# A change to a kernel

A Trainium2 kernel in raw Bass. Each change is traced through the code before it is run; then its result is given, and at the end why.

## The inputs

From the reference program:

~~~python
D_MODEL = 1024
BATCH = 1
SEQ = 256
DEPTH = 2
N_A_LAYERS = DEPTH // 2
N_B_LAYERS = DEPTH - N_A_LAYERS
N_DENSE = (DEPTH + 1) // 2
N_MOE = DEPTH // 2
D_RNN = D_MODEL
RNN_BLOCKS = 8
RNN_BLOCK_W = D_RNN // RNN_BLOCKS
CONV_W = 4
LRU_C = 8.0
HEAD_DIM = 64
N_Q_HEADS = D_MODEL // HEAD_DIM
N_KV_HEADS = 4
GROUP = N_Q_HEADS // N_KV_HEADS
WINDOW = 128
BLOCK = 128
ROPE_THETA = 10000.0
D_FF = 3 * D_MODEL
N_EXPERTS = 8
TOP_K = 2
D_FF_EXPERT = 7 * D_MODEL // 2
EPS = 1e-6
F32 = jnp.float32
kernel_name = "hybrid_rglru_yoco_swa_sink_moe"
~~~

The reference program's inputs, by name, type and shape:

~~~text
x: float32 [1, 256, 1024]
c: float32 [1, 1024]
positions: int32 [1, 256]
ada_w: float32 [2, 1024, 6144]
ada_b: float32 [2, 6144]
mix_norm: float32 [2, 1024]
ffn_norm: float32 [2, 1024]
a_w_in: float32 [1, 1024, 2048]
a_conv_w: float32 [1, 4, 1024]
a_conv_b: float32 [1, 1024]
a_gx_w: float32 [1, 8, 128, 128]
a_gx_b: float32 [1, 1024]
a_ga_w: float32 [1, 8, 128, 128]
a_ga_b: float32 [1, 1024]
a_lambda: float32 [1, 1024]
a_w_out: float32 [1, 1024, 1024]
kv_norm: float32 [1024]
kv_ada_w: float32 [1024, 2048]
kv_ada_b: float32 [2048]
w_kv: float32 [1024, 512]
k_norm: float32 [64]
b_w_q: float32 [1, 1024, 1024]
b_q_norm: float32 [1, 64]
b_sinks: float32 [1, 16]
b_w_o: float32 [1, 1024, 1024]
f_w_gu: float32 [1, 1024, 6144]
f_w_down: float32 [1, 3072, 1024]
m_router: float32 [1, 1024, 8]
m_w_gu: float32 [1, 8, 1024, 7168]
m_w_down: float32 [1, 8, 3584, 1024]
~~~

## The kernel

This version passes the check below. Parts that the changes do not touch are left out, as marked.

~~~python
import math
from contextlib import ExitStack
import concourse.bass as bass
from concourse import mybir
F32 = mybir.dt.float32
I32 = mybir.dt.int32
F32R = mybir.dt.float32r
BF16 = mybir.dt.bfloat16
ALU = mybir.AluOpType
ACT = mybir.ActivationFunctionType
AX = mybir.AxisListType
P = 128
D = 1024
SEQ = 256
KC = D // P
# ... lines 16 to 44 left out
def build(nc, x, c, positions, inv_freq, ada_w, ada_b, mix_norm, ffn_norm, a_w_in, a_conv_w, a_conv_b,
# ... lines 46 to 48 left out
    with ctx:
# ... lines 50 to 55 left out
        A = sb("A", [P, KC, SEQ])
# ... lines 57 to 65 left out
        ident = sb("ident", [P, P])
        ones = sb("ones", [P, P])
        mean_w = sb("mean_w", [P, P])
        before = sb("before", [P, P])
# ... lines 70 to 103 left out
        with ExitStack() as region:
            def shared(name, shape, dt=F32):
                return region.enter_context(nc.sbuf_tensor(name, shape, dt))
            H = shared("H", [P, KC, SEQ])
# ... lines 108 to 135 left out
        ada_acc = lambda v: (H[:, 2 * (v - 26):2 * (v - 26) + 2, :].rearrange("p k n -> p (k n)") if v >= 26 else
# ... lines 137 to 189 left out
        x_new = sem("x_new")
# ... lines 191 to 193 left out
        xn_done = sem("xn_done")
        h_done = sem("h_done")
        tap_done = sem("tap_done")
        h_more = sem("h_more")
# ... lines 198 to 239 left out
        ht_tp = sem("ht_tp")
        ht_done = sem("ht_done")
# ... lines 242 to 343 left out
        def ada_summed_by(t):
            return [v for n, (p, _) in enumerate(dense_steps) for v, k in ada_ops_beside(n)
                    if k == KC - 1 and dense_pair_time(n) == t]
        def ada_events():
            sum_at, turn_at = {}, {}
            for t in range(PAIRS_DENSE):
                n = dense_steps.index((t, 3))
                for i, v in enumerate(ada_summed_by(t)):
# ... lines 352 to 359 left out
        def ada_unit(v):
            w, v0 = (ada_w[0], 0) if v < 12 else (kv_ada_w, 12) if v < 16 else (ada_w[1], 16)
            unit(("ada", v), cols_of(w, (v - v0) * UC), ada_used(v))
# ... lines 363 to 404 left out
        for n, (kind, e, t, h) in enumerate(moe_units):
# ... lines 406 to 412 left out
        for i, (kind, _, t, h) in enumerate(job_units):
# ... lines 414 to 451 left out
        rows_bank = lambda i: bank[(6, 7, 0, 1)[i]]
# ... lines 453 to 465 left out
        def _(sp):
# ... lines 467 to 470 left out
            for u, parts in enumerate(units):
# ... lines 472 to 485 left out
            def job(j, e, blk=0):
                gu = m_w_gu[0][bass.ds(e, 1)].rearrange("o r n -> (o r) n")
                down = m_w_down[0][bass.ds(e, 1)].rearrange("o r n -> (o r) n")
                for i, (kind, _, t, h) in enumerate(job_units):
# ... lines 490 to 502 left out
        def _(pool):
# ... lines 504 to 512 left out
            do(nc.gpsimd.affine_select(out=ident[:, :], in_=ones[:, :], compare_op=ALU.is_equal, fill=0.0, base=0,
# ... lines 514 to 517 left out
            for i, (sign, op) in enumerate(((1, ALU.is_ge), (-1, ALU.is_gt), (1, ALU.is_ge))):
# ... lines 519 to 556 left out
        def _(act):
# ... lines 558 to 574 left out
            def norm(q, affines, chunks=KC):
                table(ACT.Sqrt)
                for i in range(4):
                    act.wait_ge(x_new, 4 * q + i + 1)
# ... lines 579 to 603 left out
            for k in range(KC):
                act.wait_ge(xn_done, k // 2 + 1)
                act.wait_ge(mod_ready, 1)
                then(nc.scalar.activation(H[:, k, :], A[:, k, :], ACT.Identity, scale=aff[:, k:k + 1],
# ... lines 608 to 657 left out
            def dense_hi(n):
                t, part = dense_steps[n]
                if part == 0 or (part == 4 and t % 2 == 0):
                    slot, at = full_at[name_of[("gu", t) if part == 0 else ("down", t // 2)]]
                    act.wait_ge(ring_full[slot], at)
# ... lines 663 to 673 left out
            for n, (t, part) in enumerate(dense_steps):
                if n >= WB:
                    dense_hi(n)
                for v, at in ada_sum_at_step.items():
                    if at + WB == n:
                        ada_copy(v)
                m = t - 1 if part < 4 else t
                if (part == 0 and t) or (m == PAIRS_DENSE - 1 and part == 4):
                    act.wait_ge(dense_used, dense_steps.index((m, 3)) + 1)
                    after(act, gl_ready, m)
                    for i in range(2):
                        nc.scalar.activation(silu[:, i, :], bank[i][:, 0:SEQ], ACT.Silu).then_inc(silu_done, 1)
                if (part == 1 and t) or (m == PAIRS_DENSE - 1 and part == 4):
                    act.wait_ge(hid_done, m + 1)
                    nc.scalar.activation(gh[:, m % 2, :, :], silu[:, :, :], ACT.Copy).then_inc(gh_ready, 1)
            for v in range(10, 10 + ADA_IN_DENSE):
                if ada_sum_at_step.get(v, DSTEPS) + WB >= DSTEPS:
                    ada_copy(v)
            ra = Signal(rope_a)
            act.wait_ge(rope_d, 1)
            then(nc.scalar.activation(sin2[:, :, 32:64], ang[:, :, :], ACT.Sin), ra)
            then(nc.scalar.activation(turn[:, :, :], ang[:, :, :], ACT.Abs), ra)
            then(nc.scalar.activation(cos2[:, :, 0:32], turn[:, :, :], ACT.Sin, scale=-1.0, bias=half_pi[:, 0:1]), ra)
            norm(2, [(H, 16, 48), (C, 24, 64)])
            qs, rq, qk = Signal(qsq_done), Signal(rq_done), Signal(qkT_done)
            def squares(T):
                w = 256 if T < 2 else UC
                a = T
                act.wait_ge(acc_full[a % 2], a // 2 + 1)
                if T == 1:
                    ada_copy(25)
                if T >= 2:
                    act.wait_ge(ss_done, T - 1)
                then(nc.scalar.activation(sqb[:, T % 2, 0:w], bank[a % 2][:, 0:w], ACT.Square), qs)
            def roots(T):
                nh = 4 if T < 2 else 8
                act.wait_ge(ss_done, T + 1)
                then(nc.scalar.activation(ssq[:, T % 2, 0:nh], ssq[:, T % 2, 0:nh], ACT.Sqrt, scale=1.0 / HD,
                                          bias=eps[:, 0:1]), rq)
            def copy_T(T):
                act.wait_ge(qk_tp, T + 1)
                dst = kT if T < 2 else B
                c0, n = (0, T) if T < 2 else (4 * ((T - 2) // 2), T % 2)
                then(nc.scalar.activation(dst[:, c0:c0 + 4, n * P:(n + 1) * P],
                                          turned_bank[:, :].rearrange("p (a n) -> p a n", a=4), ACT.Copy), qk)
            for T in range(4):
                squares(T)
                roots(T)
                if T in (1, 2):
                    copy_T(T - 1)
            copy_T(2)
            copy_T(3)
            squares(4)
            roots(4)
            ex, pt = Signal(exp_done), Signal(pT_evac)
            def exps(p):
                act.wait_ge(nm_done, p + 1)
                for j in range(2):
                    h = 2 * p + j
                    nc.scalar.activation(Pb[p % 3][:, j, 0:P], Pb[p % 3][:, j, 0:P], ACT.Exp, bias=nm[:, h, 0:1],
                                         accum_out=sm[:, h, 0:1])
                    nc.scalar.activation(Pb[p % 3][:, j, P:3 * P], Pb[p % 3][:, j, P:3 * P], ACT.Exp,
                                         bias=nm[:, h, 1:2], accum_out=sm[:, h, 1:2])
                act.wait_ge(es_set, p + 1)
                then(nc.scalar.activation(es[:, 2 * p:2 * p + 2, :], es[:, 2 * p:2 * p + 2, :], ACT.Exp), ex)
            def copy_p(p):
                act.wait_ge(pT_mm, p + 1)
                if p >= 2:
                    act.wait_ge(pv_mm, p - 1)
                then(nc.scalar.activation(PT[:, 2 * (p % 2):2 * (p % 2) + 2, :], psum[:, 4:6, 0:3 * P], ACT.Copy), pt)
            exps(0)
            copy_T(4)
            for p in range(NH // 2):
                if p + 1 < NH // 2:
                    exps(p + 1)
                copy_p(p)
                if p == 0:
                    squares(5)
                    roots(5)
                if p == 1:
                    copy_T(5)
# ... lines 755 to 762 stand in the diff
            then(nc.scalar.activation(rts[:, 4, :], rts[:, 3, :], ACT.Exp), Signal(rt_a))
            act.dma_start(h_rows.ap().rearrange("(b p) n -> p b n", p=P), htok[:, :, :]).then_inc(h_stored, 16)
            def take(b, signal, at):
                act.wait_ge(signal, at)
                for i in range(2):
                    nc.scalar.activation(xe[:, b, 4 * i:4 * i + 4, :],
                                         bank[6 + i][:, 0:4 * CAP].rearrange("p (k s) -> p k s", k=4),
                                         ACT.Copy).then_inc(xe_ready, 1)
            def xrow_out(n):
                act.wait_ge(xrow_tp, n + 1)
                row = (y, xg)[n]
                for i in range(2):
                    ins = nc.scalar.activation(row[:, 512 * i:512 * i + 512], bank[6 + i][:, :], ACT.Copy)
                    ins.then_inc(xrow_done, 1)
                act.wait_ge(xrow_done, 2 * n + 2)
                act.dma_start(out[0][n * P:(n + 1) * P, :], row[:, :]).then_inc(out_set, 16)
            def g2_out():
                act.wait_ge(g2_mm, 1)
                for i in range(2):
                    nc.scalar.activation(g2row[:, 512 * i:512 * i + 512], bank[6 + i][:, :],
                                         ACT.Copy).then_inc(g2_done, 1)
            def silu_of(t, q, g_end):
                act.wait_ge(unit_used, g_end)
                after(act, hs_ready, q)
                if t < SUPERS - 1:
                    nc.scalar.activation(sg[:, :], gate_banks[:, 0:768], ACT.Silu).then_inc(silu_ready, 1)
                else:
                    nc.scalar.activation(sg[0:CAP, 0:512], gate_banks[0:CAP, 0:512], ACT.Silu).then_inc(silu_ready, 1)
                    for b in range(TBLKS):
                        nc.scalar.activation(up_tail[TB * b:TB * b + TB, :], gate_banks[96:128, 256 * b:256 * b + 256],
                                             ACT.Copy).then_inc(up_moved, 1)
            def hidden_out(t, q):
                act.wait_ge(hT_mm, q + 1)
                if t < SUPERS - 1:
                    nc.scalar.activation(hT[:, :, :], side_banks[:, 0:768].rearrange("p (i s) -> p i s", s=P),
                                         ACT.Copy).then_inc(hT_ready, 1)
                else:
                    nc.scalar.activation(hT_tail[:, :, :], side_banks[:, 0:4 * CAP].rearrange("p (i s) -> p i s", s=CAP),
                                         ACT.Copy).then_inc(hT_ready, 1)
            def last_quarter(b, signal):
                return nc.scalar.activation(y[TB * b:TB * b + TB, 768:1024], y_banks[96:128, 256 * b:256 * b + 256],
                                            ACT.Copy).then_inc(signal, 1)
            def y_out(e):
                act.wait_ge(unit_used, used_up_to(moe_units, "d", e, SUPERS - 1))
                if e:
                    act.wait_ge(y_added, 16 * e)
                else:
                    act.wait_ge(out_set, 16 * NB)
                for b in range(TBLKS):
                    last_quarter(b, y_moved)
            take(0, xg_mm, 1)
            for n, (kind, e, t, h) in enumerate(moe_units):
                q = SUPERS * e + t
                if h < halves(kind, t) - 1:
                    if kind == "g" and t == 1 and e:
                        y_out(e - 1)
                    continue
                if kind == "g":
                    if q:
                        hidden_out((t - 1) % SUPERS, q - 1)
                    silu_of(t, q, n + 1)
                elif kind == "u" and e == 0 and 1 <= t <= NB:
                    xrow_out(t - 1)
                elif kind == "d" and (e, t) == (0, 1):
                    g2_out()
                elif kind == "d" and t == SUPERS - 2 and e + 1 < E:
                    take((e + 1) % 2, xg_tp, e + 1)
                elif kind == "d" and (e, t) == (E - 1, SUPERS - 2):
                    hidden_out(SUPERS - 1, SUPERS * E - 1)
            y_out(E - 1)
            def job(j, e, blk=0):
                take(0, xg_mm, j + (2 - E))
                for n, (kind, _, t, h) in enumerate(job_units):
                    if h < halves(kind, t) - 1:
                        continue
                    if kind == "g":
                        if t:
                            hidden_out(t - 1, j * SUPERS + (t - 1))
                        silu_of(t, j * SUPERS + t, j * UNITS + (n + 1))
                    elif kind == "d" and t == SUPERS - 2:
# ... lines 843 to 852 left out
        def _(dve):
# ... lines 854 to 861 left out
            xs = Signal(x_new)
# ... lines 863 to 876 left out
            def ada_chunk(v, k):
                slot, at = full_at[name_of[("ada", v)]]
                w = ring[slot][:, 0:KC * UC].rearrange("p (k n) -> p k n", k=KC)[:, k, :]
                if k == 0:
                    if v >= 4:
                        dve.wait_ge(ada_mm, v - 3)
                    dve.wait_ge(ring_full[slot], at)
# ... lines 884 to 887 left out
            def ada(v):
                dve.wait_ge(ada_mm, v + 1)
                total = ada_bank(v)[:, 0:4]
                if v in TURNED:
                    total = bank[2 + v % 2][:, P:2 * P].rearrange("p (j m) -> p j m", m=32)[:, :, 0]
                then(v_.tensor_tensor(mod[:, 4 * v:4 * v + 4], total, cols[:, 4 * v:4 * v + 4], ALU.add), ad)
                if v == 3:
                    affine(0, 8, CA_MIX, mr)
                elif v == 5:
                    gate(0, 16)
                elif v == 9:
                    affine(8, 32, CB_FFN, mr)
                elif v == 11:
                    gate(1, 40)
                elif v == 15:
                    affine(16, 56, CB_KVN)
                elif v == 19:
                    affine(24, 72, CA_MIX + 8, mr)
                elif v == 21:
                    gate(2, 80)
                elif v == 25:
                    affine(32, 96, CB_FFN + 8, mr)
                elif v == 27:
                    gate(3, 104)
            xn, hm = Signal(xn_done), Signal(h_more)
# ... lines 913 to 923 left out
            for v in range(ADA_ROWS):
                ada(v)
# ... lines 926 to 968 left out
            ada(4)
# ... lines 970 to 975 left out
            ada(5)
# ... lines 977 to 1001 left out
            ada(6)
            ada_chunks(8, 4)
            ada(7)
            ada_chunks(9)
            ada(8)
            for k in range(KC):
# ... lines 1008 to 1010 left out
                if k == 1:
                    ada(9)
# ... lines 1013 to 1031 left out
            for n, (t, part) in enumerate(dense_steps):
# ... lines 1033 to 1046 left out
                for v, at in ada_turn_at_step.items():
                    if at + WB + 1 == n:
                        ada(v)
                for v, k in ada_ops_beside(n):
                    ada_chunk(v, k)
            for v in range(10, 10 + ADA_IN_DENSE):
                if ada_turn_at_step.get(v, DSTEPS) + WB + 1 >= DSTEPS:
                    ada(v)
# ... lines 1055 to 1102 left out
            for T in range(4):
                qk(T)
                if T == 1:
                    ada(25)
# ... lines 1107 to 1156 left out
            for k in range(KC // 2, KC):
                then(v_.tensor_scalar(H[:, k, :], A[:, k, :], aff[:, 32 + k:33 + k], mod[:, 88 + k:89 + k],
                                      ALU.mult, ALU.add), hm)
            dve.wait_ge(ada_mm, 28)
            for v in (26, 27):
                ada(v)
            R = lambda i: rt[:, i, :, 0:E]
# ... lines 1164 to 1239 left out
            for n, (kind, e, t, h) in enumerate(moe_units):
# ... lines 1241 to 1248 left out
            def job(j, e, blk=0):
# ... lines 1250 to 1255 left out
                for n, (kind, _, t, h) in enumerate(job_units):
# ... lines 1257 to 1270 left out
            def then_x(ins, at):
                ins.then_inc(orow_mul, 1)
                dve.wait_ge(orow_mul, at)
            more_jobs(dve, job)
        @block.tensor
        def _(pe):
            mm = nc.tensor.matmul
            def transposed(dst, src, i=ident):
                return nc.tensor.transpose(dst, src, i)
            half_ones = ones[:, :].bitcast(BF16)[:, None, :].to_broadcast([P, 2, 2 * P])
            def keep_clock(b, times):
                for _ in range(times):
                    mm(b, ident[:, :].bitcast(BF16)[:, 0:P], half_ones, start=True, stop=True)
# ... lines 1284 to 1286 left out
            transposed(bank[5][:, 0:P], pa_rows[:, :], ident[:, :])
            transposed(bank[5][:, P:P + NB_ROWS], pb_rows[0:NB_ROWS, :], ident[0:NB_ROWS, 0:NB_ROWS]).then_inc(par_tp, 1)
            pe.wait_ge(x_in, 16)
            for i in range(4):
                for a in range(2):
                    for n in range(NB):
                        last = transposed(bank[(0, 1, 6, 7)[i]][:, (2 * a + n) * P:(2 * a + n + 1) * P],
                                          xin[:, n, (2 * i + a) * P:(2 * i + a + 1) * P], ident[:, :])
                last.then_inc(x_tp, 1)
            def arrived(name):
                s, at = full_at[name_of[name]]
                pe.wait_ge(ring_full[s], at)
# ... lines 1299 to 1315 left out
            def ada_as_row(v):
                w = columns(("ada", v))
# ... lines 1318 to 1321 left out
            def ada(v):
                if v >= 2:
                    pe.wait_ge(ada_done, v - 1)
                if v < ADA_ROWS:
                    pe.wait_ge(row_done, v + 1)
                else:
                    pe.wait_ge(ada_sum, ada_sum_at(v))
                for i in range(UC // P):
                    last = mm(ada_bank(v)[:, i:i + 1], ada_acc(v)[:, i * P:(i + 1) * P], ones[:, 0:1],
                              start=True, stop=True)
                last.then_inc(ada_mm, 1)
# ... lines 1333 to 1339 left out
            def ada_turn(v):
                pe.wait_ge(ada_rowed, v - 9)
                transposed(bank[2 + v % 2][:, P:2 * P], sums[:, :], ident[:, :]).then_inc(ada_mm, 1)
# ... lines 1343 to 1346 left out
            ada(0)
            ada_as_row(1)
            keep_clock(bank[5][:, :], 4)
            ada(1)
# ... lines 1351 to 1354 left out
            ada(2)
# ... lines 1356 to 1359 left out
            ada(3)
            keep_clock(bank[5][:, :], 4)
            def in_products(T, k, a, **how):
                w = columns(("in", T // 2))
                i = 2 * (T % 2) + a
                return mm(side_bank(T % 4)[:, SEQ * a:SEQ * a + SEQ], w[:, k, i * P:(i + 1) * P], H[:, k, :], **how)
# ... lines 1366 to 1400 left out
            ada(4)
# ... lines 1402 to 1407 left out
            ada(5)
# ... lines 1409 to 1413 left out
            ada(6)
# ... lines 1415 to 1417 left out
            for k in range(KC - 2):
# ... lines 1419 to 1421 left out
                if k > 2:
                    ada(k + 4)
# ... lines 1424 to 1438 left out
            for n, (t, part) in enumerate(dense_steps):
# ... lines 1440 to 1460 left out
                for v, at in ada_turn_at_step.items():
                    if at == n:
                        ada_turn(v)
                for v, at in ada_sum_at_step.items():
                    if at == n:
# ... lines 1466 to 1476 left out
            for n in range(NB):
                T, b = acc_bank()
                for k in range(KC):
                    if n == 0:
                        pe.wait_ge(h_done, 8 + k + 1)
                    last = mm(b[:, :], H[:, k, n * P:(n + 1) * P], w_kv_[:, k, :], start=k == 0, stop=k == KC - 1)
                last.then_inc(acc_full[T % 2], 1)
            def to_T(T):
# ... lines 1485 to 1487 left out
                for i in range(4):
                    src = (kdup[:, T, :, :, :].rearrange("p h t d -> p (h t d)") if T < 2 else qw[:, T % 2, :])
                    last = transposed(turned_bank[:, i * P:(i + 1) * P], src[:, i * P:(i + 1) * P], ident[:, :])
# ... lines 1491 to 1496 left out
                    last = mm(bank[T % 2][:, :], C[:, k, n * P:(n + 1) * P], w[:, k, :], start=k == 0, stop=k == KC - 1)
                if k == KC - 1:
                    last.then_inc(acc_full[T % 2], 1)
            def scores(p):
                if p:
                    pe.wait_ge(sc_evac, p)
                pe.wait_ge(qkT_done, 4 if p < NH // 4 else 6)
                g = 2 * p // (NH // NKV)
                for j in range(2):
                    lo = HD * j
                    mm(score_bank(j)[:, 0:P], B[lo:lo + HD, p, 0:P], kT[lo:lo + HD, g, 0:P], start=True, stop=True)
                for j in range(2):
                    lo = HD * j
                    last = mm(score_bank(j)[:, P:3 * P], B[lo:lo + HD, p, P:2 * P], kT[lo:lo + HD, g, :], start=True,
                              stop=True)
                last.then_inc(sc_mm, 1)
            def probs_T(p):
                pe.wait_ge(pn_done, p + 1)
                if p:
                    pe.wait_ge(pT_evac, p)
                for j in range(2):
                    for i in range(3):
                        last = transposed(bank[4 + j][:, i * P:(i + 1) * P], Pb[p % 3][:, j, i * P:(i + 1) * P],
                                          ident[:, :])
                last.then_inc(pT_mm, 1)
            def values(p):
                pe.wait_ge(pT_evac, p + 1)
                if p:
                    pe.wait_ge(o_evac, p)
                g = 2 * p // (NH // NKV)
                v0, v1 = vt[:, 0, g * HD:(g + 1) * HD], vt[:, 1, g * HD:(g + 1) * HD]
                for j in range(2):
                    o = heads_bank[HD * j:HD * j + HD, :]
                    p_ = PT[:, 2 * (p % 2) + j, :]
                    mm(o[:, 0:P], v0, p_[:, 0:P], start=True, stop=True)
                    mm(o[:, P:2 * P], v0, p_[:, P:2 * P], start=True, stop=False)
                    last = mm(o[:, P:2 * P], v1, p_[:, 2 * P:3 * P], start=False, stop=True)
                last.then_inc(pv_mm, 1)
            def o_products(k, blocks):
                pe.wait_ge(o_evac, k + 1)
                for a in blocks:
                    w = columns(("o", a // 4))
                    last = mm(o_half(a), w[:, k, (a % 4) * P:(a % 4 + 1) * P], A[:, k, :],
                              start=k == 0 and a % 2 == 0, stop=k == KC - 1, skip_group_check=True)
                    if k == KC - 1 and a % 2:
                        last.then_inc(o_full, 1)
            for T in range(2, 4):
                acc_bank()
                q_products(T, range(KC))
                if T == 2:
                    ada_turn(25)
                to_T(T - 2)
            acc_bank()
            q_products(4, range(6))
            to_T(2)
            to_T(3)
            q_products(4, range(6, KC))
            acc_bank()
            q_products(5, range(1))
            scores(0)
            q_products(5, range(1, 4))
            scores(1)
            q_products(5, range(4, KC))
            to_T(4)
            wait_free(pe, 4)
            for p in range(NH // 2):
                if p + 2 < NH // 2:
                    scores(p + 2)
                if p:
                    values(p - 1)
                if p == 1:
                    to_T(5)
                if p == 2:
                    wait_free(pe, 5)
                    pe.wait_ge(qkT_done, 6)
                if p < 2:
                    keep_clock(bank[0][:, :], 2)
                else:
                    o_products(p - 2, range(6))
                probs_T(p)
# ... lines 1577 to 1590 stand in the diff
                else:
                    pe.wait_ge(h_more, k - KC // 2 + 1)
# ... lines 1593 to 1605 stand in the diff
            mm(bank[4][:, E:2 * E], ones[:, :], msk[:, 0, :], start=False, stop=True)
            mm(bank[4][:, 2 * E:3 * E], ones[:, :], msk[:, 0, :], start=True, stop=False)
            mm(bank[4][:, 2 * E:3 * E], ones[:, :], msk[:, 1, :], start=False, stop=True).then_inc(pos_mm, 1)
            keep_clock(bank[2][:, :], 6)
            pe.wait_ge(ht_done, 4)
            def gather(g):
                pe.wait_ge(sel_ready, g + 1)
                for k in range(KC):
                    for n in range(NB):
                        last = mm(bank[6 + k // 4][:, (k % 4) * CAP:(k % 4 + 1) * CAP],
                                  htok[:, n, k * P:(k + 1) * P], sel[:, n, :], start=n == 0, stop=n == NB - 1)
                last.then_inc(xg_mm, 1)
            def turn_rows(e):
                pe.wait_ge(xg_in, 16 * e)
                pe.wait_ge(hT_ready, SUPERS * e - 1)
                for k in range(KC):
                    last = transposed(bank[6 + k // 4][:, (k % 4) * CAP:(k % 4 + 1) * CAP],
                                      xg[0:CAP, k * P:(k + 1) * P], ident[0:CAP, 0:CAP])
                last.then_inc(xg_tp, 1)
            def x_rows(n):
                pe.wait_ge(hT_ready, n + 1)
                for k in range(KC):
                    last = transposed(bank[6 + k // 4][:, (k % 4) * P:(k % 4 + 1) * P],
                                      xT[:, k, n * P:(n + 1) * P], ident[:, :])
                last.then_inc(xrow_tp, 1)
            def g2_rows():
                pe.wait_ge(xrow_done, 2 * NB)
                for k in range(KC):
                    last = mm(bank[6 + k // 4][:, (k % 4) * P:(k % 4 + 1) * P],
                              gate1[:, 24 + k:25 + k].to_broadcast([P, P]), ident[:, :], start=True, stop=True)
                last.then_inc(g2_mm, 1)
            def lists():
                pe.wait_ge(pick_ready, NB * E)
                pe.wait_ge(xrow_done, 2)
                for e in range(E):
                    for n in range(NB):
                        last = mm(bank[7][0:CAP, 2 * e:2 * e + 2], pick[:, n, e, :], tg[:, n, e, :],
                                  start=n == 0, stop=n == NB - 1)
                last.then_inc(lists_mm, 1)
            def rounds(banks, block, w, first, last):
                for c0, n in ((0, 512), (512, 256)):
                    for j in range(TBLKS):
                        mm(banks[TB * j:TB * j + TB, c0:c0 + n], block(j, j), w[:, c0:c0 + n], start=first, stop=last,
                           skip_group_check=True)
                    for r in range(c0 // 256, (c0 + n) // 256):
                        ins = mm(banks[TB * TBLKS:, 256 * r:256 * r + 256], block(TBLKS, r), w[:, 768:1024],
                                 start=first and r % 2 == 0, stop=last, skip_group_check=True)
                return ins
            def in_step(kind, b, h, i, w):
                k = 4 * h + i
                return rounds(gate_banks if kind == "g" else up_banks,
                              lambda j, n: xe[:, b, k, TB * n:TB * n + TB], w[:, i, :], k == 0, k == KC - 1)
            def down_step(t, h, i, w):
                c = 4 * h + i
                R, at = c // 2, c % 2
                def block(j, n):
                    if t == SUPERS - 1:
                        return hT_tail[:, c, TB * n:TB * n + TB]
                    if R < TBLKS:
                        return hT[:, 2 * R + at, TB * n:TB * n + TB]
                    return hT[:, 2 * n + at, CAP:CAP + TB]
                return rounds(y_banks, block, w[:, i, :], t == 0 and c == 0, t == SUPERS - 1 and c == 3)
            def hidden_T(t, q):
                pe.wait_ge(hs_ready, q + 1)
                if t < SUPERS - 1:
                    for i in range(6):
                        last = transposed(side_banks[:, i * P:(i + 1) * P], hs[:, i * P:(i + 1) * P], ident[:, :])
                else:
                    for i in range(4):
                        last = transposed(side_banks[:, i * CAP:(i + 1) * CAP], hs[0:CAP, i * P:(i + 1) * P],
                                          ident[0:CAP, 0:CAP])
                last.then_inc(hT_mm, 1)
            gather(0)
            for n, (kind, e, t, h) in enumerate(moe_units):
                q = SUPERS * e + t
                w = moe_raw(n)
                if kind == "g" and h == 0:
                    after(pe, silu_ready, q)
                    if t == 0:
                        after(pe, hs_ready, q)
# ... lines 1686 to 1693 left out
                slot, at = full_at[U0 + n]
                pe.wait_ge(ring_full[slot], at)
# ... lines 1696 to 1723 left out
            def job(j, e, blk=0):
                gather(j + (1 - E))
                for n, (kind, _, t, h) in enumerate(job_units):
# ... lines 1727 to 1753 left out
                for b in range(NB):
                    last = transposed(bank[7][0:CAP, b * P:(b + 1) * P], selg[:, b, :], ident[:, :])
# ... lines 1756 to 1782 left out
~~~

## The check

Each version is built for the chip and then run in the instruction-level simulator with its race detector on. The run must end, and the outputs must be finite and agree with the reference within bounds. A version can fail by a data race, a semaphore race, a deadlock, NaN or inf, wrong values, a read of memory that it has not written, or a refusal by the build. The simulator fills memory that was never written with NaN and refuses most reads of bytes that still belong to an earlier tile.

## Change 1, to the kernel above

~~~diff
--- before.py
+++ after.py
@@ -755,8 +755,10 @@
             act.wait_ge(ada_mm, 28)
             norm(3, [(H, 32, 88)], KC // 2)
             ht = Signal(ht_done)
-            for i in range(4):
-                act.wait_ge(ht_tp, i + 1)
+            for at, i in enumerate((0, 2, 1, 3)):
+                act.wait_ge(ht_tp, at + 1)
+                if i >= 2:
+                    act.wait_ge(h_more, KC // 2)
                 then(nc.scalar.activation(htok[:, i // 2, 512 * (i % 2):512 * (i % 2) + 512], rows_bank(i)[:, :],
                                           ACT.Copy), ht)
             act.wait_ge(rt_d, 1)
@@ -1577,14 +1579,20 @@
             assert tasks[0] == acc_tasks
             values(NH // 2 - 1)
             pe.wait_ge(sc_evac, NH // 2)
+            for v in (26, 27):
+                ada(v)
             for k in range(6):
                 o_products(k, (6, 7))
             o_products(6, range(8))
             o_products(7, range(8))
-            for v in (26, 27):
-                ada(v)
             stats(3)
             keep_clock(bank[0][:, :], 7)
+            pe.wait_ge(x_new, 16)
+            def h_rows_of(i):
+                for a in range(4):
+                    last = transposed(rows_bank(i)[:, a * P:(a + 1) * P],
+                                      H[:, 4 * (i % 2) + a, (i // 2) * P:(i // 2 + 1) * P], ident[:, :])
+                last.then_inc(ht_tp, 1)
             for k in range(KC):
                 if k < KC // 2:
                     pe.wait_ge(h_done, 24 + k + 1)
@@ -1593,13 +1601,12 @@
                 for n in range(NB):
                     last = mm(bank[5][:, n * E:(n + 1) * E], H[:, k, n * P:(n + 1) * P], rt_w[:, k, :],
                               start=k == 0 and n == 0, stop=k == KC - 1, skip_group_check=True)
+                if k == KC // 2 - 1:
+                    h_rows_of(0)
+                    h_rows_of(2)
             last.then_inc(rt_mm, 1)
-            pe.wait_ge(x_new, 16)
-            for i in range(4):
-                for a in range(4):
-                    last = transposed(rows_bank(i)[:, a * P:(a + 1) * P],
-                                      H[:, 4 * (i % 2) + a, (i // 2) * P:(i // 2 + 1) * P], ident[:, :])
-                last.then_inc(ht_tp, 1)
+            h_rows_of(1)
+            h_rows_of(3)
             pe.wait_ge(mask_ready, 1)
             mm(bank[4][:, 0:E], before[:, :], msk[:, 0, :], start=True, stop=True)
             mm(bank[4][:, E:2 * E], before[:, :], msk[:, 1, :], start=True, stop=False)
~~~

### Trace

1. Hunks in order.
   - ACT: htok copies are taken in the order i = 0, 2, 1, 3, wait on ht_tp at 1..4, and gain `act.wait_ge(h_more, KC // 2)` for i = 2, 3.
   - PE: `ada(26)`, `ada(27)` move from behind `o_products(7, range(8))` to directly behind the `sc_evac` wait.
   - PE: `x_new >= 16` moves in front of the router loop, and `h_rows_of(i)` is defined.
   - PE: rows 0 and 2 are transposed after router step k = 3, rows 1 and 3 after `rt_mm`. Banks are 6, 0, 7, 1 in that order.

2. Do the two orders agree? PE increments ht_tp for i = 0, 2, 1, 3. ACT waits 1 for i = 0 (bank 6), 2 for i = 2 (bank 0), 3 for i = 1 (bank 7), 4 for i = 3 (bank 1). The pairing is exact. The ht signal still receives four increments, and PE later waits `ht_done, 4`.

3. Are the values placed correctly? For i = 2 the source is H chunks 0..3, tokens 128..255; the destination is htok[:, 1, 0:512]. For i = 1 the source is H chunks 4..7, tokens 0..127; the destination is htok[:, 0, 512:1024]. Both match the old mapping. Each transpose is float32 [128,128] into 128 columns, and four fill one 2 KiB bank.

4. Is H complete before each read? For k = 3 PE has waited `h_done, 28`, so chunks 0..3 are written. Rows 1 and 3 follow k = 7, where PE waited `h_more, 4`. DVE makes those four increments in `for k in range(KC // 2, KC)`. PE's k = 4 wait for h_more 1 implies a starting value of zero. Both reads are covered.

5. Does the helper spoil `last.then_inc(rt_mm, 1)`? The name `last` inside `h_rows_of` is local to that function. The outer `last` after k = 7 is the router matmul of n = 1. Router accumulation is in bank 5; the inserted transposes write banks 6 and 0, so their clearing of has_written bits cannot touch it. The Trainium skill's PSUM page limits that clearing to one bank.

6. Can the early ACT copies overwrite something live? The placement of htok is left out. A is [P, 8, 256], the same 2048 elements as htok. If htok lies over A, i = 0 covers chunks 0..1, i = 2 chunks 4..5, i = 1 chunks 2..3, i = 3 chunks 6..7. DVE reads A chunks 4..7 for H, and the h_more wait of 4 stands before i = 2. Chunks 0..3 feed H through h_done. PE's last read of A is in o_products, completed before x_new reaches 16. The added wait matches this layout; the printed lines give no other late reader.

7. Can the h_more wait close a cycle? DVE produces h_more from A, aff and mod columns 88 and up, which come from `ada(25)` or earlier. It waits for `ada_mm, 28` only after those four. PE transposes rows 0 and 2 without needing ACT's copies, then continues to k = 4. No cycle arises here.

8. Are banks 6 and 0 free when rows 0 and 2 are written? PE waits x_new 16 first, so the output-projection sums have been consumed. `keep_clock(bank[0])` is on PE and precedes. The bank of stats(3) is left out, but ACT's increments to h_done 28 follow its norm. Banks 7 and 1 are written after h_more 4, as before.

9. Does `ada(26)` read its sums correctly when early? `ada_acc` names H chunks 0..1 for 26 and 2..3 for 27. `pe.wait_ge(ada_sum, ada_sum_at(v))` remains inside `ada`. ACT waits `ada_mm, 28` before norm(3) rewrites H. The producer lines of those sums are left out. A deadlock would need them to stand behind x_new or o_full, on their engine or through a wait on another engine; nothing printed shows that.

10. Which bank does `ada` write? The definition of ada_bank is left out. It was not a rows bank (6, 7, 0, 1) in the version that passes: DVE reads it after h_more 4, unordered with those full-bank transposes. Nor was it an o_half bank, since `ada` followed the last o_products while DVE read the o sums. The remaining places are the unused score bank, bank 4 and, if its number, which is left out, is none of those excluded above, the heads bank; bank 5 receives router products around the DVE read.

11. Are those free at the new point? A score bank is covered by `pe.wait_ge(sc_evac, NH // 2)`. Bank 4 is covered by `pT_evac >= 8` in `values(7)`. The heads bank is different: `values(7)` has just written it, and its evacuation is o_evac 8, waited for only in `o_products(7, ...)`. The old position stood behind that wait and the new one does not. If ada_bank(26) or (27) is the heads bank, the write races with the evacuation, unless the ada_sum wait implies it. The PSUM page makes same-bank access by two engines a collision. Neither the bank nor the producer order is printed, so this remains a conditional risk.

12. Can o_products clobber the ada result before DVE reads it? By step 10 the ada bank is no o_half bank, so `start=k == 0 and a % 2 == 0` on blocks 6, 7 clears another bank. The o weights and the o_evac waits are inside o_products and unchanged.

13. Do the later matmuls lose a wait? mask_ready, pos_mm and `keep_clock(bank[2])` stand where they did. `x_new >= 16` was already implied by the inputs of norm(3), so the earlier wait adds no new dependency for the router.

14. Weighing: the reordered transposes and copies are closed by h_done 28, h_more 4 and x_new 16. The riskiest shown access is the early ACT write of htok for i = 2, closed by `act.wait_ge(h_more, KC // 2)`. What remains open is `ada` without o_evac 8 on a bank not printed, a possible data race but not one shown. The forecast is a pass, with that race as the main alternative.

Verdict before the run: it passes the check (chance of passing: 62 in 100).

### Result

The version passed the check.

## Why change 1 passed

A near version failed with a data race:

~~~text
RaceCondition: Single-core race (core 0)
WRITE(A) without proper synchronization with prior op READ(A) which is DVE instruction #660, but this WRITE is only synchronized with DVE instructions through #657.
Prior Instruction I-3662 : DVE TensorScalarPtr wait:S[xn_done]>=16 out=[dt.float32@H_set+1024:[[2048, 128], [1, 256]]] in=[dt.float32@A_set+1024:[[2048, 128], [1, 256]], dt.float32@aff_set+36:[[40, 128], [1, 1]], dt.float32@mod_set+92:[[112, 128], [1, 1]]] op0=AluOpType.mult reverse0=False op1=AluOpType.add reverse1=False apply_transpose=False is_tensor_scalar_addr=False is_scalar_tensor_tensor=False is_tensor_tensor_scan=False negate_second_output=False  update:S[h_more]++1
[cut]
~~~

From that version to this one:

~~~diff
--- before.py
+++ after.py
@@ -758,4 +758,6 @@
             for at, i in enumerate((0, 2, 1, 3)):
                 act.wait_ge(ht_tp, at + 1)
+                if i >= 2:
+                    act.wait_ge(h_more, KC // 2)
                 then(nc.scalar.activation(htok[:, i // 2, 512 * (i % 2):512 * (i % 2) + 512], rows_bank(i)[:, :],
                                           ACT.Copy), ht)
~~~

The easiest place to break is the copy for `i = 2`. The message reports a write over bytes of `A_set` that DVE still reads, and the repair touches only the `htok` copies, so together they show that `htok` lies over A. In A's layout `htok[:, 1, 0:512]` is elements 1024 to 1535, which is chunks 4 and 5. The last readers of those chunks are the DVE `tensor_scalar` instructions that build H for k = 4..7 and increment `h_more`.

In the old order every `ht_tp` increment came after the whole router loop, whose `pe.wait_ge(h_more, k - KC // 2 + 1)` reached 4. Now PE transposes rows 0 and 2 after k = 3, so `ht_tp` at 2 implies `h_done` 28 and `x_new` 16 but no `h_more`. The near version lacked `act.wait_ge(h_more, KC // 2)`. Its message names the DVE read at `A_set+1024`, with `aff_set+36` and `mod_set+92`: chunk 4. The part shown does not name the writer. The repair adds only this wait, and of the copies it stands before, only `i = 2` lacked `h_more` 4, since `ht_tp` at 3 and 4 follows router step k = 7; so the writer is the `i = 2` copy. Adding the wait orders the write behind all four reads.

The deciding rule comes from the message and the code: a write on one engine needs a semaphore path from the other engine's last read of the same bytes. Copy 0 writes chunks 0 and 1, covered through `h_done`; copy 1 writes chunks 2 and 3; copy 3 already inherits `h_more` 4 through PE.

On a chip. No chip run of this version is shown, and a pass in the simulator leaves that open.

The trace in hindsight. The forecast was right. Step 6 decided it: it placed `i = 2` on chunks 4 and 5 and closed the access with the `h_more` wait, and the message confirms the reader, while the repair together with the message confirms the overlay. Step 6 assumed the overlay of htok on A, since its declaration is left out. Steps 8 to 11 rested on the unprinted `ada_bank`, `stats` and the producers of `ada_sum`. The pass shows no race or deadlock reported for the earlier `ada(26)` and `ada(27)` in the simulator, so the doubt of step 11 is not a fault there; it does not show which bank they use.

To carry over. When a producer's signal is moved earlier, list every wait its old place carried for consumers, and check each consumer's write against the last readers of the bytes it overlays, on other engines too.
